# A change to a kernel

A Trainium2 kernel in Tile. Each change is traced through the code before it is run; then its result is given, and at the end why.

## The inputs

From the reference program:

~~~python
D_MODEL = 1024
BATCH = 1
SEQ = 256
DEPTH = 2
GRID_W = 64
CTX_LEN = 256
N_MIXERS = 2
N_ATTN_LAYERS = (DEPTH + 1) // 2
N_HGRN_LAYERS = DEPTH // 2
EPS = 1e-6
HEAD_DIM = 64
N_HEADS = D_MODEL // HEAD_DIM
N_KV_HEADS = 4
GROUP = N_HEADS // N_KV_HEADS
WINDOW = 128
BLOCK = 128
ROPE_THETA = 10000.0
ATTN_IN_W = (N_HEADS + 2 * N_KV_HEADS) * HEAD_DIM
HG_EXPAND = 128
HG_HEADS = D_MODEL // HG_EXPAND
HG_DK = HG_EXPAND
HG_DV = D_MODEL // HG_HEADS
HG_DF = HG_HEADS * HG_DK
HG_CHUNK = 32
HG_SPLITS = [HG_DF, 2 * HG_DF, 3 * HG_DF, 3 * HG_DF + D_MODEL]
HG_IN_W = 3 * HG_DF + 2 * D_MODEL
D_FF = 2816
CONV_W = 3
SWA_HEADS = 8
SWA_KV_HEADS = 2
SWA_HEAD_DIM = 64
SWA_WINDOW = 128
SWA_BLOCK = 128
GLA_HEADS = 4
GLA_DK = D_MODEL // 2 // GLA_HEADS
GLA_DV = D_MODEL // GLA_HEADS
GLA_GATE_RANK = 16
GLA_TAU = 16.0
GLA_CHUNK = 64
SWA_Q_W = SWA_HEADS * SWA_HEAD_DIM
SWA_KV_W = SWA_KV_HEADS * SWA_HEAD_DIM
GLA_K_W = GLA_HEADS * GLA_DK
GLA_V_W = GLA_HEADS * GLA_DV
def setup_inputs(seed=0):
    out = dict(first_inputs(seed))
    for name, value in second_inputs(seed + 1).items():
        if name != "x":
            out[name + "_2"] = value
    return out
def setup_inputs(seed=0):
    import zlib
    import numpy as np
    out = dict(_drawn_inputs(seed))
    spreads = {}
    factors = {'norm1_g': 3.311,
     'attn_q_gain': 8.0,
     'attn_k_gain': 8.0,
     'attn_sink': 8.0,
     'hgrn_o_gain': 4.027,
     'hgrn_lb_logits': 4.58,
     'ffn_conv_b': 7.127,
     'ffn1_norm_2': 4.309,
     'mix_norm_2': 3.1,
     'swa_q_norm_2': 8.0,
     'swa_k_norm_2': 8.0,
     'swa_sinks_2': 58.551,
     'gla_gate_bias_2': 3.032,
     'gla_out_norm_2': 6.448,
     'ffn2_norm_2': 5.189}
    for name, (base, spread) in spreads.items():
        noise = np.random.default_rng([zlib.crc32(name.encode()), seed]).standard_normal(out[name].shape)
        drawn = base * np.exp(spread * noise) if base else spread * noise
        out[name] = __import__('jax').numpy.asarray(drawn.astype(out[name].dtype))
    for name, factor in factors.items():
        out[name] = (out[name] * factor).astype(out[name].dtype)
    return out
~~~

## The kernel

This version passes the check below. Parts that the changes do not touch are left out, as marked.

~~~python
from contextlib import ExitStack
import numpy as np
import concourse.bacc as bacc
import concourse.bass as bass
import concourse.tile as tile
from concourse import mybir
from concourse.bass_utils import run_bass_kernel_spmd
F32 = mybir.dt.float32
F32R = mybir.dt.float32r
BF16 = mybir.dt.bfloat16
I32 = mybir.dt.int32
U8 = mybir.dt.uint8
# ... lines 13 to 15 left out
P = 128
D = 1024
T = 256
FF = 2816
NF = FF // P
EPS = 1e-6
NEG = -float(2 ** 100)
HALF = 1024
MAGIC = float(0x5F3759DF)
PHASES = ("l0", "l1", "s0", "s1")
LOW = [0, 1, 2, 3, 8, 9, 10, 11]
HIGH = [4, 5, 6, 7, 12, 13, 14, 15]
HEAD_COLS = np.concatenate([np.r_[LOW[c] * 64:LOW[c] * 64 + 64, HIGH[c] * 64:HIGH[c] * 64 + 64] for c in range(8)])
SWA_COLS = np.concatenate([np.r_[c * 64:c * 64 + 64, (4 + c) * 64:(4 + c) * 64 + 64] for c in range(4)])
VEC = [("ada_b", 96), ("norm1_g", 16), ("norm2_g", 16), ("conv_w", 132), ("conv_b", 44), ("q_gain", 1), ("k_gain", 1),
       ("o_gain", 1), ("lb", 16), ("ffn1_norm", 16), ("mix_norm", 16), ("ffn2_norm", 16), ("swa_q", 2), ("swa_k", 2),
       ("gla_bias", 8), ("gla_norm", 16), ("sink", 16), ("swa_sink", 16)]
VOFF = {}
NVEC = 0
# ... lines 35 to 41 stand in the diff
    COFF[_n] = NCST
    NCST += _w
WIDE = ("mm", "ax")
NARROW = ("mm",)
LEVELS = [1, 2, 4, 8, 16, 32, 64]
def constants():
    c = np.zeros((P, NCST), np.float32)
    def put(name, a):
        c[:a.shape[0], COFF[name]:COFF[name] + a.shape[1]] = a
    put("ident", np.eye(P, dtype=np.float32))
    pa = np.zeros((P, P), np.float32)
    pr = np.zeros((P, P), np.float32)
    for p in range(P):
        if (p % 32) < 16:
            pa[p + 16, p] = -1.0
        else:
            pa[p - 16, p] = 1.0
        if (p % 64) < 32:
            pr[p + 32, p] = -1.0
        else:
            pr[p - 32, p] = 1.0
    hs = np.zeros((P, 2), np.float32)
    hs[:64, 0] = 1.0
# ... lines 65 to 70 stand in the diff
    put("mlt", np.where(j < i, NEG, 0.0).astype(np.float32))
    put("mle", np.where(j <= i, NEG, 0.0).astype(np.float32))
    t = np.arange(T)
    d = np.arange(P) % 64
    inv = (np.float32(10000.0) ** (-np.arange(16, dtype=np.float32) / np.float32(16))).astype(np.float32)
    pos = np.where((d < 32)[:, None], (t // 64)[None, :], (t % 64)[None, :]).astype(np.float32)
    ang = pos * inv[d % 16][:, None]
    ra = np.concatenate([pa, np.cos(ang), np.sin(ang)], 1).astype(np.float32)
    inv = (np.float32(10000.0) ** (-np.arange(0, 64, 2, dtype=np.float32) / np.float32(64))).astype(np.float32)
    ang = t[None, :].astype(np.float32) * inv[d % 32][:, None]
    rr = np.concatenate([pr, np.cos(ang), np.sin(ang)], 1).astype(np.float32)
    return c, np.stack([ra, rr])
def level_masks():
    m = np.zeros((P, 7, 512), np.float32)
    s = np.arange(P)
    for li, L in enumerate(LEVELS):
        nb = P // (2 * L)
        blk = np.arange(64) // L
# ... lines 89 to 91 left out
    return m.reshape(P, -1)
class Act:
    def __init__(s, b, n, N, name):
        s.N = N
        s.per = 1024 // N
        nt = -(-n // s.per)
        s.h = [b.u4([P, s.per, N], F32R, f"{name}h{i}") for i in range(nt)]
        s.l = [b.u4([P, s.per, N], F32R, f"{name}l{i}") for i in range(nt)]
    def hi(s, k):
        return s.h[k // s.per][:, k % s.per, :]
    def lo(s, k):
        return s.l[k // s.per][:, k % s.per, :]
class Unit:
    pass
class Stream:
    LOOK = 3
    def __init__(s, b, dram):
        s.b, s.dram = b, dram
        s.specs = []
        s.halves = []
        s.raw = None
        s.cur = -1
        s.pos = HALF
# ... lines 115 to 124 stand in the diff
        b.nc.vector.tensor_tensor(out=lo, in0=src, in1=hi.bitcast(F32), op=ALU.subtract)
        s.halves.append((hi, lo))
    def prefetch(s, upto):
        upto = min(upto, 2 * s.dram.shape[0])
        while len(s.halves) < upto:
            s._emit()
    def block(s, spec, n=P):
        if s.pos + n > HALF:
            assert s.pos == HALF
            s.pos = 0
            s.cur += 1
            s.prefetch(s.cur + 1 + s.LOOK)
        hi, lo = s.halves[s.cur]
        r = (hi[:, s.pos:s.pos + n], lo[:, s.pos:s.pos + n])
        s.pos += n
        s.specs.append(spec)
        return r
def cols(i, n=P):
    return slice(i * n, (i + 1) * n)
class Kernel:
    def __init__(s, tc, ctx, a, out, phases=PHASES, taps=None):
        s.tc, s.nc, s.a, s.out, s.phases, s.taps = tc, tc.nc, a, out, phases, taps
        nc = s.nc
        s.cp = ctx.enter_context(tc.tile_pool(name="cp", bufs=1))
        s.wp = ctx.enter_context(tc.tile_pool(name="wp", bufs=2))
        s.up = ctx.enter_context(tc.tile_pool(name="up", bufs=2))
        s.pp = ctx.enter_context(tc.tile_pool(name="pp", bufs=4, space=bass.MemoryType.PSUM))
        s.ws = Stream(s, a["wst"])
        s.uid = 0
        s.mmi = 0
        s.mmseq = WIDE
        s.bg = []
        s.sides = []
    def tick(s, n=1):
        for _ in range(n):
            while s.bg:
                try:
                    next(s.bg[0])
# ... lines 163 to 165 left out
    def side(s, g):
        s.sides.append(g)
    def step(s, n=1):
        for _ in range(n):
            for g in list(s.sides):
                try:
                    next(g)
# ... lines 173 to 180 left out
    def nm(s, x):
        s.uid += 1
        return f"{x}_{s.uid}"
    def raw(s, name):
        return s.wp.tile([P, 2 * HALF], F32, tag="raw", name=name, bufs=2)
    def u4(s, shape, dt=F32, name="u"):
        return s.up.tile(shape, dt, tag="u4", name=s.nm(name), bufs=20)
    def t2(s, shape, dt=F32, name="t"):
        return s.up.tile(shape, dt, tag="t2", name=s.nm(name), bufs=14)
    def sm(s, n, name="s", dt=F32):
        return s.up.tile([P, n], dt, tag="sm", name=s.nm(name), bufs=24)
    def mm(s, name="mm"):
        s.mmi += 1
        tag = s.mmseq[s.mmi % len(s.mmseq)]
        return s.pp.tile([P, 512], F32, tag=tag, name=s.nm(name), bufs=3 if tag == "mm" else 5)
    def ax(s, name="ax"):
        return s.pp.tile([P, 512], F32, tag="ax", name=s.nm(name), bufs=5)
    def c(s, name, a=0, b=None):
        o = COFF[name]
        w = dict(CST)[name]
        return s.cst[:, o + a:o + (w if b is None else b)]
    def v(s, name, i, n=1):
        return s.vec[:, VOFF[name] + i:VOFF[name] + i + n]
    def ap(s, t, off, dims):
        return bass.AP(tensor=t.tensor, offset=t.offset + off, ap=[t.ap[0]] + [list(d) for d in dims])
    def load(s):
        nc = s.nc
        s.cst = s.cp.tile([P, NCST], F32, name="cst")
        s.vec = s.cp.tile([P, NVEC], F32, name="vec")
        s.msk = s.cp.tile([P, 7 * 512], U8, name="msk")
        s.XC = s.cp.tile([P, 8, 512], F32, name="XC")
        s.S = s.cp.tile([P, 8, 32], F32, name="S")
        s.mod = s.cp.tile([P, 2, 48, 2], F32, name="mod")
        s.s1 = s.cp.tile([P, 2, 16, 2], F32, name="s1")
        s.identr = s.cp.tile([P, P], F32R, name="identr")
        s.mskr = s.cp.tile([P, 3, P], F32R, name="mskr")
        s.lbt = s.cp.tile([P, 2, 8], F32, name="lbt")
# ... lines 218 to 227 stand in the diff
        for i, m in enumerate(("mgt", "mlt", "mle")):
            nc.vector.tensor_copy(s.mskr[:, i, :], s.c(m))
    def load_late(s):
        nc = s.nc
        for i in range(7):
            m = s.t2([P, 512], name="mk")
            nc.scalar.dma_start(out=m, in_=s.a["msk"][:, cols(i, 512)])
            nc.gpsimd.tensor_copy(s.msk[:, cols(i, 512)], m)
    def lower_bound(s):
# ... lines 237 to 241 left out
        nc.vector.tensor_tensor(out=e[:, 0:8], in0=l0, in1=mx, op=ALU.subtract)
        nc.vector.tensor_tensor(out=e[:, 8:16], in0=l1, in1=mx, op=ALU.subtract)
        nc.scalar.activation(e, e, AF.Exp)
        r = s.sm(8)
        nc.vector.tensor_tensor(out=r, in0=e[:, 0:8], in1=e[:, 8:16], op=ALU.add)
        nc.vector.reciprocal(r, r)
        p0 = s.sm(8)
        p1 = s.sm(8)
        nc.vector.tensor_tensor(out=p0, in0=e[:, 0:8], in1=r, op=ALU.mult)
        nc.vector.tensor_tensor(out=p1, in0=e[:, 8:16], in1=r, op=ALU.mult)
        nc.vector.tensor_tensor(out=p1, in0=p0, in1=p1, op=ALU.add)
        nc.vector.tensor_tensor(out=s.lbt[:, 0, :], in0=p1, in1=p0, op=ALU.subtract)
# ... lines 254 to 281 stand in the diff
        out = s.mod[:, l, g * 16:(g + 1) * 16, :].rearrange("p (j b) t -> p j b t", b=4)
        in0 = s.ap(pt, 0, [[32, 4], [128, 4], [1, 2]])
# ... lines 284 to 292 stand in the diff
        s.nc.vector.scalar_tensor_tensor(s.s1[:, l, which * 8:which * 8 + 8, :], s.mod[:, l, base:base + 8, :], 1.0,
                                         s.ap(gain, 0, [[1, 8], [0, 2]]), ALU.add, ALU.mult)
    def ada_vec(s, l):
        nc = s.nc
        sb = [s.u4([P, 1024], name="sb") for _ in range(2)]
        for st in range(2):
            nc.sync.dma_start(out=sb[st], in_=s.a["cb"][:, st])
            nc.scalar.activation(sb[st], sb[st], AF.Silu)
        for i in range(24):
            w = s.raw(s.nm("adav"))
            nc.sync.dma_start(out=w, in_=s.a["adat"][i])
            for j in range(2):
                for st in range(2):
                    junk = s.t2([P, 1024], BF16, name="junk")
                    nc.vector.scalar_tensor_tensor(junk, w[:, cols(j, 1024)], 1.0, sb[st], ALU.mult, ALU.mult,
                                                   accum_out=s.mod[:, l, 2 * i + j, st:st + 1])
            yield
        m = s.mod[:, l]
        nc.vector.tensor_tensor(out=m, in0=m, in1=s.ap(s.v("ada_b", l * 48, 48), 0, [[1, 48], [0, 2]]), op=ALU.add)
        s.ada_gain(l, 0)
        s.ada_gain(l, 1)
        yield
    def rsqrt(s, src, n, mul, add):
        nc = s.nc
        a, y, t = s.sm(n), s.sm(n), s.sm(n)
        nc.vector.tensor_scalar(a, src, mul, add, ALU.mult, ALU.add)
        nc.vector.tensor_scalar(y.bitcast(I32), a.bitcast(I32), -0.5, MAGIC, ALU.mult, ALU.add)
        for _ in range(3):
            nc.vector.tensor_tensor(out=t, in0=y, in1=y, op=ALU.mult)
            nc.vector.scalar_tensor_tensor(t, t, -0.5, a, ALU.mult, ALU.mult)
            nc.vector.scalar_tensor_tensor(y, t, 1.5, y, ALU.add, ALU.mult)
        return y
    def xstat(s, m, c0, N):
        nc = s.nc
        x = s.XC[:, m, c0:c0 + N]
        if m == 0:
            s.sqs = s.t2([P, N], name="sqs")
            nc.scalar.activation(s.sqs, x, AF.Square)
        else:
            q = s.t2([P, N], name="sq")
            nc.scalar.activation(q, x, AF.Square)
            nc.vector.tensor_tensor(out=s.sqs, in0=s.sqs, in1=q, op=ALU.add)
    def xgain(s, m, gain):
        nc = s.nc
        x = s.XC[:, m, :T]
        if gain[0] == "shift":
            l = gain[1]
            if m == 0:
                s.xg = Act(s, 8, T + 2, "xg")
                for h, lo in zip(s.xg.h, s.xg.l):
                    i = 3 * s.xg.h.index(h)
                    n = min(3, 8 - i)
                    b = s.mod[:, l, 24 + i:24 + i + n, :]
                    nc.scalar.copy(h[:, 0:n, T:T + 2], b)
                    nc.vector.tensor_tensor(out=lo[:, 0:n, T:T + 2], in0=b, in1=h[:, 0:n, T:T + 2].bitcast(F32), op=ALU.subtract)
            g = s.s1[:, l, 8 + m, 0:1]
        else:
            if m == 0:
                s.xg = Act(s, 8, T, "xg")
            g = s.v(gain[0], gain[1] * 8 + m)
        hi, lo = s.xg.hi(m)[:, 0:T], s.xg.lo(m)[:, 0:T]
        nc.scalar.activation(hi, x, AF.Copy, scale=g)
        nc.vector.scalar_tensor_tensor(lo, x, g, hi.bitcast(F32), ALU.mult, ALU.subtract)
    def xdone(s, m, nxt, st=0):
        if nxt is None:
            return
        if nxt[0] == "mod":
# ... lines 360 to 362 left out
        s.xstat(m, st * T, T)
    def xmod(s, m, st, l, which):
        if m == 0 and st == 0:
            s.xs = [s.u4([P, 2, 512], name="xs") for _ in range(4)]
        s.nc.gpsimd.tensor_scalar(s.xs[m // 2][:, m % 2, cols(st, T)], s.XC[:, m, cols(st, T)],
                                  s.s1[:, l, which * 8 + m, st:st + 1], None, ALU.mult)
    def colsum(s, sqs, N):
        ps = s.ax("ss")
        for t in range(N // P):
            s.nc.tensor.matmul(ps[:, t:t + 1], sqs[:, cols(t)], s.c("one", 0, 1), start=True, stop=True)
        return ps
    def rowbc(s, r, nt, ps):
        for t in range(nt):
            s.nc.tensor.matmul(ps[:, cols(t)], r[:, t:t + 1].to_broadcast([P, P]), s.c("ident"), start=True, stop=True)
    def headbc(s, r, nt, stride, o, ps):
        for t in range(nt):
            for hd in range(2):
                i = t * stride + o + hd
                s.nc.tensor.matmul(ps[64 * hd:64 * hd + 64, cols(t)], r[:, i:i + 1].to_broadcast([P, 64]), s.c("ident"),
                                   start=True, stop=True, tile_position=(0, 64 * hd))
    def norm_mod(s, sqs, l, which, st):
        nc = s.nc
        r = s.rsqrt(s.colsum(sqs, T)[:, 0:2], 2, 1.0 / D, EPS)
        yield
        ps = s.ax("rb")
        s.rowbc(r, 2, ps)
        if st == 0:
            s.h = Act(s, 8, 512, "h")
        sh = 0 if which == 0 else 24
        for k in range(8):
            t = s.t2([P, T], name="nt")
            nc.vector.tensor_tensor(out=t, in0=ps[:, :T], in1=s.xs[k // 2][:, k % 2, cols(st, T)], op=ALU.mult)
            b = s.mod[:, l, sh + k, st:st + 1]
            hi, lo = s.h.hi(k)[:, cols(st, T)], s.h.lo(k)[:, cols(st, T)]
            nc.scalar.activation(hi, t, AF.Identity, bias=b)
            nc.vector.scalar_tensor_tensor(lo, t, b, hi.bitcast(F32), ALU.add, ALU.subtract)
        yield
    def by_stream(s, wb, act, l, gidx, nxt, ns, pre=()):
        for st in range(ns):
            for m in range(8):
                ps = pre[m] if m < len(pre) else s.lin(wb(m), act, T, o=st * T)
                x = s.XC[:, m, cols(st, T)]
                s.nc.vector.scalar_tensor_tensor(x, ps[:, :T], s.mod[:, l, gidx + m, st:st + 1], x, ALU.mult, ALU.add)
                s.xdone(m, nxt, st)
                s.step()
            if nxt is not None and nxt[0] == "mod":
                s.side(s.norm_mod(s.sqs, nxt[1], nxt[2], st))
    def lin_late(s, wb, act, n):
        pss = [s.mm() for _ in range(2)]
        for m, ps in enumerate(pss):
            for k, w in enumerate(wb(m, range(n - 1))):
                s.mm3(ps[:, :T], w, act, k, T, k == 0, False)
        for m, ps in enumerate(pss):
            s.mm3(ps[:, :T], wb(m, [n - 1])[0], act, n - 1, T, False, True)
        return pss
    def lin_streams(s, wbs, act):
        pss = [s.mm() for _ in wbs]
        n = len(wbs[0])
        for ps, wb in zip(pss, wbs):
            for i in range(n):
                s.mm3(ps[:, :T], wb[i], act, i, T, i == 0, i == n - 1)
            s.step()
        s.flush()
        for i in range(n):
# ... lines 427 to 451 stand in the diff
    def norm_second_bc(s, r):
        nc = s.nc
        ps = s.ax("rb")
        s.rowbc(r, 2, ps)
        rb = s.up.tile([P, T], F32, tag="rb", name=s.nm("rb"), bufs=2)
        nc.vector.tensor_copy(rb, ps[:, :T])
        return rb
    def mm3(s, ps, w, act, k, N, first, last, o=0):
        t = s.nc.tensor
        hi, lo = act.hi(k)[:, o:o + N], act.lo(k)[:, o:o + N]
        t.matmul(ps, w[0], hi, start=first, stop=False)
        t.matmul(ps, w[0], lo, start=False, stop=False)
        t.matmul(ps, w[1], hi, start=False, stop=last)
    def mm3t(s, ps, w, act, k, tt, first, last):
        t = s.nc.tensor
        hi, lo = act.hi(k)[:, cols(tt)], act.lo(k)[:, cols(tt)]
        t.matmul(ps, hi, w[0], start=first, stop=False)
        t.matmul(ps, hi, w[1], start=False, stop=False)
        t.matmul(ps, lo, w[0], start=False, stop=last)
    def wblocks(s, name, l, m, ks, rows=None):
        return [s.ws.block((name, l, cols(k) if rows is None else rows[cols(k)], m)) for k in ks]
    def lin(s, wb, act, N, o=0):
        ps = s.mm()
        n = len(wb)
# ... lines 476 to 509 stand in the diff
            for t in range(4):
                nc.tensor.matmul(ss[:, t * 4 + 2 * c:t * 4 + 2 * c + 2], sq[:, cols(t)], s.c("hsel"), start=True, stop=True)
        rk = s.rsqrt(ss[:, 0:16], 16, 1.0 / 64, EPS)
# ... lines 513 to 521 stand in the diff
            nc.vector.tensor_tensor(out=kT[c], in0=rb, in1=kT[c], op=ALU.mult)
            s.rope(kT[c][:, 0:T])
            for hd in range(2):
                r, ro = s.hrow(hd), s.hrow(1 - hd)
                k = kT[c][r, :]
                nc.scalar.copy(kh[hd][r, c, :], k)
                nc.vector.tensor_tensor(out=kl[r, c, :], in0=k, in1=kh[hd][r, c, :].bitcast(F32), op=ALU.subtract)
                nc.vector.tensor_copy(kh[hd][ro, c, :], k)
        kk = kh, kl
        o = Act(s, 8, 512, "o")
        s.mmseq = NARROW
        sink = lambda c: s.v("sink", 2 * c, 2)
        aq = s.attn_q(pq, 512, s.v("q_gain", 0), sink(0), True)
        qq = next(aq)
        px = []
        for c in range(9):
# ... lines 538 to 540 left out
            pv = s.attn_pv0(c - 1, prev, vt, o) if c > 0 else iter(())
            if c == 0:
                next(aq)
            if c < 7:
                ps = s.mm()
                wb = s.wblocks("attn_w_in", 0, qcol(c + 1), range(8))
                for k in range(4):
                    s.mm3(ps, wb[k], h, k, 512, k == 0, False)
            next(sc, None)
            next(pv, None)
            s.tick()
            if c < 7:
                for k in range(4, 8):
                    s.mm3(ps, wb[k], h, k, 512, False, k == 7)
                aq = s.attn_q(ps, 512, s.v("q_gain", 0), sink(c + 1), True)
                qq = next(aq)
            next(pv, None)
            next(sc, None)
            s.tick()
            if c < 7:
                next(aq)
            next(pv, None)
            next(sc, None)
        s.drain()
        s.mmseq = WIDE
        s.by_stream(lambda m: s.wblocks("attn_w_out", 0, cols(m), range(8), HEAD_COLS), o, 0, 16, ("mod", 0, 1), 2)
    def rope_load(s, i):
        s.rt = s.cp.tile([P, 640], F32, tag="rt", name=s.nm("rt"))
        s.nc.scalar.dma_start(out=s.rt, in_=s.a["rope"][i])
    def rope(s, x):
        nc = s.nc
        pr = s.ax("rope")
# ... lines 573 to 576 left out
        nc.vector.tensor_tensor(out=x, in0=t[:, 0, :], in1=t[:, 1, :], op=ALU.add)
    def hrow(s, hd):
        return slice(64 * hd, 64 * hd + 64)
    def attn_q(s, ps, N, gain, sink, parts=False):
        nc = s.nc
        nt = N // P
        sq = s.t2([P, N], name="sqq")
        nc.scalar.activation(sq, ps[:, :N], AF.Square)
        q = s.t2([P, N], name="qg")
        nc.scalar.activation(q, ps[:, :N], AF.Copy, scale=gain)
# ... lines 587 to 589 left out
        ss = s.ax("ssq")
        for t in range(nt):
            nc.tensor.matmul(ss[:, 2 * t:2 * t + 2], sq[:, cols(t)], s.c("hsel"), start=True, stop=True)
        r.scl = s.rsqrt(ss[:, 0:2 * nt], 2 * nt, 1.0, 64 * EPS)
        r.nscl = s.sm(2 * nt)
# ... lines 595 to 598 left out
        if parts:
            r.hl = [s.t2([P, N], F32R, name="qhl") for _ in range(2)]
            for hd in range(2):
                a, b = s.hrow(hd), s.hrow(1 - hd)
                nc.scalar.copy(r.hl[hd][a, :], q[a, :])
                nc.vector.tensor_tensor(out=r.hl[hd][b, :], in0=q[a, :], in1=r.hl[hd][a, :].bitcast(F32), op=ALU.subtract)
        yield
    def softmax(s, pss, t0, nt, W, qq, sink, name):
        nc = s.nc
        scl, nscl, nsink = qq.scl, qq.nscl, qq.nsink
        n = 2 * nt
        mx, nm, es, sm = s.sm(n), s.sm(n), s.sm(n), s.sm(n)
        for hd in range(2):
            nc.vector.tensor_reduce(out=mx[:, hd * nt:(hd + 1) * nt], in_=pss[hd][:, 0:nt * W].rearrange("p (t w) -> p t w", t=nt),
                                    axis=AX.X, op=ALU.max)
        ps = []
# ... lines 615 to 632 left out
    def attn_scores0(s, c, qq, kk, sink, px):
# ... lines 634 to 641 left out
        for t in range(2):
            pss = [s.ax("sc") for _ in range(2)]
# ... lines 644 to 648 left out
        pss = [s.ax("sc") for _ in range(2)]
# ... lines 650 to 654 left out
    def attn_pv0(s, c, pr, vt, o):
# ... lines 656 to 663 left out
                    nc.tensor.transpose(ptx[:, kt * 256 + t * 128:kt * 256 + t * 128 + 128], px[t][hd][:, 0, cols(kt)], s.c("ident"))
# ... lines 665 to 671 left out
                nc.tensor.transpose(ptc[:, cols(t)], px[t][hd][:, 0, cols(2 + kt)], s.c("ident"))
            for t in range(2):
                nc.tensor.transpose(ptc[:, cols(2 + t)], pc[hd][:, t, cols(kt)], s.c("ident"))
# ... lines 675 to 682 left out
        for kt in range(2):
            for hd in range(2):
                nc.tensor.matmul(po[r[hd], :], vt[:, 2 + kt, vc[hd]], tcs[2 * hd + kt], start=kt == 0, stop=False,
                                 tile_position=(0, 64 * hd))
        for kt in range(2):
            for hd in range(2):
                nc.tensor.matmul(po[r[hd], 0:256], vt[:, kt, vc[hd]], tx[hd][:, cols(kt, 256)], start=False, stop=kt == 1,
                                 tile_position=(0, 64 * hd))
        s.split(o.hi(c), o.lo(c), po)
        yield
    def ffn_first(s, l, h, ns, nxt):
        nc = s.nc
        N = T * ns
        up = lambda m: (s.wblocks("ffn_w_up", l, cols(m), range(8)), s.wblocks("ffn_w_up", l, cols(NF + m), range(8)))
        parts = [range(0, 8), range(8, 15), range(15, 22)] if ns == 2 else [range(22)]
        rb = None
        for pi, part in enumerate(parts):
            hid = Act(s, len(part), N, "hid")
            pre = {}
            last = pi == len(parts) - 1
            for i, m in enumerate(part):
# ... lines 704 to 708 left out
                else:
# ... lines 710 to 714 left out
                    if m == 0:
                        rb = s.norm_second_bc(r)
# ... lines 717 to 752 left out
    def hgrn(s, h):
        nc = s.nc
        W = "hgrn_w_in"
        s.mmseq = NARROW
        oT = [s.u4([P, 4, T], name="oT") for _ in range(2)]
        units = [Unit() for _ in range(4)]
        for _ in s.hgrn_proj(units[0], 0, h):
# ... lines 760 to 775 left out
        s.mmseq = WIDE
# ... lines 777 to 794 left out
    def hgrn_proj(s, r, u, h):
        nc = s.nc
        W = "hgrn_w_in"
# ... lines 798 to 803 left out
        wb = lambda d, hh: s.wblocks(W, 0, cols(8 + (1 - d) * 8 + 2 * u + hh), range(8))
# ... lines 805 to 820 left out
        pss = [s.mm() if i < 3 else s.ax() for i in range(4)]
# ... lines 822 to 827 left out
        for i, ps in enumerate(pss):
# ... lines 829 to 840 left out
    def hgrn_act2(s, r, u):
# ... lines 842 to 847 left out
        for t in (r.Gc, r.U):
            for hh in range(2):
                hd = 2 * u + hh
                nc.scalar.activation(t[:, :, hh, :], t[:, :, hh, :], AF.Ln, scale=s.lbt[:, 1, hd:hd + 1],
                                     bias=s.lbt[:, 0, hd:hd + 1])
    def hgrn_levels(s, r, u):
# ... lines 854 to 861 left out
        one = s.c("one", 0, 1).to_broadcast([P, T - 1])
# ... lines 863 to 888 left out
        for i in range(4):
            hh, tt = i // 2, i % 2
# ... lines 891 to 908 left out
    def hgrn_out(s, r, oT):
# ... lines 910 to 936 left out
            nc.tensor.matmul(ss[:, i:i + 1], sq[:, i // 2, cols(i % 2)], s.c("one", 0, 1), start=True, stop=True)
        rs = s.rsqrt(ss[:, 0:4], 4, 1.0 / 128, EPS)
        yield
        rb = s.ax("rbo")
# ... lines 941 to 943 left out
    def level_mm_hgrn(s, E, L, li, Ad):
# ... lines 945 to 947 left out
        for i in range(8):
            d, hh, tt = i // 4, (i // 2) % 2, i % 2
# ... lines 950 to 955 left out
    def ffn_second(s, names, l, nxt):
# ... lines 957 to 959 left out
        rb = None
        st = {}
        def finish(m, pg, pu):
            t = s.t2([P, T], name="gt")
            nc.vector.tensor_tensor(out=t, in0=pg[:, :T], in1=st["rb"], op=ALU.mult)
# ... lines 965 to 977 left out
                nc.vector.tensor_scalar(rh, st["rb"], 0.5, None, ALU.mult)
# ... lines 979 to 986 left out
    def mix(s, l, nxt):
        nc = s.nc
        W = "w_in_2"
# ... lines 990 to 992 left out
        lin = lambda base, m: s.lin(s.wblocks(W, l, cc(base, m), range(8)), h, T)
# ... lines 994 to 1000 left out
        s.mmseq = NARROW
# ... lines 1002 to 1007 left out
        pk = [lin(kb0, 0)]
        r = s.norm_second()
        pk.append(lin(kb0, 1))
        rb = s.norm_second_bc(r)
# ... lines 1012 to 1048 left out
        pv = lin(va0, 0)
# ... lines 1050 to 1055 left out
        for c in range(4):
            pq = s.lin(s.wblocks(W, l, qa0 + SWA_COLS[cols(c)], range(8)), h, T)
# ... lines 1058 to 1062 left out
            if c == 0:
                pt = s.ax("svp")
                for tt in range(2):
                    nc.tensor.transpose(pt[:, cols(tt)], vT[:, cols(tt)], s.c("ident"))
                nc.scalar.copy(sw.vt, pt[:, :T].rearrange("p (a b) -> p a b", a=2))
            s.step()
        for hf in range(2):
            pss = [s.mm() for _ in range(2)]
# ... lines 1071 to 1091 left out
        s.mmseq = WIDE
# ... lines 1093 to 1118 left out
    def gla_levels(s, r, K, U, V, q):
# ... lines 1120 to 1133 left out
        for hf in range(2):
            pd = s.ax("gpd")
            for i in range(4):
                hh, tt = 2 * hf + i // 2, i % 2
# ... lines 1138 to 1142 left out
        for li, L in enumerate(LEVELS + [128]):
# ... lines 1144 to 1147 left out
            if L < 128:
                nb = 64 // L
                for i in range(8):
                    hh, tt = i // 2, i % 2
                    nc.tensor.matmul(pl[:, cols(i, 64)], E[:, hh, cols(tt)], s.ap(E, hh * 256 + tt * 128 + L, [[2 * L, nb], [1, L]]),
                                     start=True, stop=True)
                xx = 4 * nb
# ... lines 1155 to 1163 left out
    def gla_out(s, r, vb, ob):
        nc = s.nc
        Ad, Ac = r.Ad, r.Ac
        sqs = []
        rs = []
        for i in range(7):
            if i < 4:
# ... lines 1171 to 1173 left out
                for j in range(2):
                    po = s.ax("gpo")
                    vc = slice(hh * 256 + j * 128, hh * 256 + j * 128 + 128)
# ... lines 1177 to 1182 left out
            if 1 <= i < 5:
                sq = sqs[i - 1]
                ss = s.ax("ssb")
                for tt in range(2):
                    for j in range(2):
                        nc.tensor.matmul(ss[:, tt:tt + 1], sq[:, j, cols(tt)], s.c("one", 0, 1), start=j == 0, stop=j == 1)
                rs.append(s.rsqrt(ss[:, 0:2], 2, 1.0 / 256, EPS))
            if 2 <= i < 6:
                hh = i - 2
                ps = s.ax("rbb")
                s.rowbc(rs[hh], 2, ps)
# ... lines 1194 to 1196 left out
    def swa_k(s, sw, l, ps, rb):
        nc = s.nc
        kT = sw.kT = s.t2([P, T], name="skT")
        nc.vector.tensor_tensor(out=kT, in0=ps[:, :T], in1=rb, op=ALU.mult)
# ... lines 1201 to 1203 left out
        ss = s.ax("ssk")
        for t in range(2):
            nc.tensor.matmul(ss[:, 2 * t:2 * t + 2], sq[:, cols(t)], s.c("hsel"), start=True, stop=True)
        rk = s.rsqrt(ss[:, 0:4], 4, 1.0 / 64, EPS)
        yield
        pb = s.ax("rbk")
# ... lines 1210 to 1227 left out
    def swa_scores(s, sw, c, g, l, qq, px):
# ... lines 1229 to 1231 left out
        W = 128 * (g + 1)
        pss = [s.ax("sc") for _ in range(2)]
        for hd in range(2):
            rr = slice(64 * hd, 64 * hd + 64)
            nc.tensor.matmul(pss[hd][:, 0:W], q[rr, cols(g)], kT[rr, 0:W], start=True, stop=False)
            if g == 1:
                nc.tensor.matmul(pss[hd][:, 0:128], s.identr, s.mskr[:, 2, :], start=False, stop=False)
            nc.tensor.matmul(pss[hd][:, W - 128:W], s.identr, s.mskr[:, 0, :], start=False, stop=True)
        px[c, g] = s.softmax(pss, g, 1, W, qq, sink, "p0")
    def swa_pt(s, px, c):
# ... lines 1242 to 1244 left out
        for hd in range(2):
            pt = s.ax("spt")
            nc.tensor.transpose(pt[:, 0:128], p0[hd][:, 0, :], s.c("ident"))
            nc.tensor.transpose(pt[:, 128:256], p1[hd][:, 0, 0:128], s.c("ident"))
            nc.tensor.transpose(pt[:, 256:384], p1[hd][:, 0, 128:256], s.c("ident"))
            t = s.t2([P, 384], name="stx")
            nc.scalar.copy(t, pt[:, 0:384])
            tx.append(t)
        return tx
    def swa_pv(s, sw, c, tx, o):
        nc = s.nc
        po = s.ax("spo")
        r = [slice(64 * hd, 64 * hd + 64) for hd in range(2)]
        for hd in range(2):
            nc.tensor.matmul(po[r[hd], 0:256], sw.vt[:, 0, r[hd]], tx[hd][:, 0:256], start=True, stop=False, tile_position=(0, 64 * hd))
        for hd in range(2):
            nc.tensor.matmul(po[r[hd], 128:256], sw.vt[:, 1, r[hd]], tx[hd][:, 256:384], start=False, stop=True,
                             tile_position=(0, 64 * hd))
        s.split(o.hi(c), o.lo(c), po[:, :T])
    def build(s):
        nc = s.nc
        ph = s.phases
# ... lines 1267 to 1285 stand in the diff
                s.bg = [s.ada_vec(1)]
            s.ffn_first(0, s.h, 2, ("mod", 1, 0) if "l1" in ph else None)
        else:
            s.load_late()
            s.lower_bound()
        if "l1" in ph:
            if "l0" not in ph:
                s.bg = [s.ada_vec(1)]
                s.drain()
                for st in range(2):
                    for m in range(8):
                        s.xdone(m, ("mod", 1, 0), st)
                    s.side(s.norm_mod(s.sqs, 1, 0, st))
# ... lines 1299 to 1302 left out
        else:
            if "s0" in ph or "s1" in ph:
# ... lines 1305 to 1307 left out
        if "s0" in ph or "s1" in ph:
            s.rope_load(1)
        for l in range(2):
# ... lines 1311 to 1314 left out
            s.ffn_second(("ffn2_w_gate_2", "ffn2_w_up_2", "ffn2_w_down_2"), l, ("ffn1_norm", 1) if l == 0 and "s1" in ph else None)
        for i in range(4):
            nc.sync.dma_start(out=s.out[:, 2 * i:2 * i + 2, :], in_=s.XC[:, 2 * i:2 * i + 2, 0:s.out.shape[2]])
def feat(a):
    a = np.asarray(a)
    return np.ascontiguousarray(a.reshape(-1, P).T)
def layout(inp):
    g = {k: np.asarray(v) for k, v in inp.items()}
    x = np.concatenate([g["x"][0], g["ctx"][0]], 0).T
# ... lines 1324 to 1330 stand in the diff
    arr["cb"] = np.ascontiguousarray(np.broadcast_to(cc[None], (P, 2, D)))
    two = lambda a: np.concatenate([a, a], 0)
    sink = g["attn_sink"][0][np.array([[LOW[c], HIGH[c]] for c in range(8)]).reshape(-1)]
    ssink = g["swa_sinks_2"][:, np.array([[c, 4 + c] for c in range(4)]).reshape(-1)].reshape(-1)
    parts = {
        "ada_b": feat(g["ada_b"]), "norm1_g": feat(g["norm1_g"]), "norm2_g": feat(g["norm2_g"]),
        "conv_w": feat(g["ffn_conv_w"]), "conv_b": feat(g["ffn_conv_b"]),
        "q_gain": two(g["attn_q_gain"].T), "k_gain": two(g["attn_k_gain"].T), "o_gain": g["hgrn_o_gain"].T,
        "lb": feat(g["hgrn_lb_logits"]), "ffn1_norm": feat(g["ffn1_norm_2"]), "mix_norm": feat(g["mix_norm_2"]),
# ... lines 1340 to 1343 left out
    arr["vec"] = np.ascontiguousarray(np.concatenate([parts[n] for n, _ in VEC], 1))
    assert arr["vec"].shape == (P, NVEC)
    arr["cst"], arr["rope"] = constants()
    arr["msk"] = level_masks()
    arr["gw"] = np.ascontiguousarray(g["gla_w_gate_2"].transpose(1, 0, 2))
    glr = g["w_in_2"][:, :, 3840:3856]
    arr["glr"] = np.ascontiguousarray(glr.reshape(2, 8, P, 16).transpose(0, 2, 1, 3))
    return arr, g
def pack(specs, g, nch):
    buf = np.zeros((nch, P, 2 * HALF), np.float32)
    pos = 0
    for name, l, rows, c in specs:
        w = g[name][l][rows]
        w = w[:, c]
        n = w.shape[1]
        ch, o = divmod(pos, 2 * HALF)
        buf[ch, :, o:o + n] = w
# ... lines 1361 to 1367 stand in the diff
    a = {}
    for k, sh in SHAPES.items():
        a[k] = nc.dram_tensor(f"in_{k}_dram", sh, F32, kind="ExternalInput").ap()
    a["wst"] = nc.dram_tensor("in_wst_dram", (nchunk, P, 2 * HALF), F32, kind="ExternalInput").ap()
    out = nc.dram_tensor("out_0_dram", (P, 8, width), F32, kind="ExternalOutput").ap()
    with tile.TileContext(nc) as tc, ExitStack() as ctx:
        k = Kernel(tc, ctx, a, out, phases)
        k.build()
    return nc, k.ws.specs
def kernel(**inputs):
    nc, specs = build()
    arr, g = layout(inputs)
    arr["wst"] = pack(specs, g, NCHUNK)
    r = run_bass_kernel_spmd(nc, [{f"in_{k}_dram": v for k, v in arr.items()}], core_ids=[0])
    o = np.asarray(r.results[0]["out_0_dram"])
    return np.ascontiguousarray(o.transpose(2, 1, 0).reshape(1, T, D))
~~~

## The check

Each version is built for the chip and then run in the instruction-level simulator with its race detector on. The run must end, and the outputs must be finite and agree with the reference within bounds. A version can fail by a data race, a semaphore race, a deadlock, NaN or inf, wrong values, a read of memory that it has not written, or a refusal by the build. The simulator fills memory that was never written with NaN and refuses most reads of bytes that still belong to an earlier tile. Tile gives a tile its slot at its first write; tiles of one tag take their slots in the order in which the code first writes them, while other ready work may be reordered; a deadlock over slots is found when the kernel is built.

## Change 1, to the kernel above

~~~diff
--- before.py
+++ after.py
@@ -35,7 +35,7 @@
 for _n, _w in VEC:
     VOFF[_n] = NVEC
     NVEC += _w
-CST = [("ident", 128), ("hsel", 2), ("one", 2), ("mgt", 128), ("mlt", 128), ("mle", 128)]
+CST = [("ident", 128), ("hsel", 2), ("one", 2), ("sel", 2), ("mgt", 128), ("mlt", 128), ("mle", 128)]
 COFF = {}
 NCST = 0
 for _n, _w in CST:
@@ -65,6 +65,10 @@
     hs[64:, 1] = 1.0
     put("hsel", hs)
     put("one", np.ones((P, 2), np.float32))
+    sel = np.zeros((P, 2), np.float32)
+    for g in range(2):
+        sel[g::32, g] = 1.0
+    put("sel", sel)
     i = np.arange(P)[:, None]
     j = np.arange(P)[None, :]
     put("mgt", np.where(j > i, NEG, 0.0).astype(np.float32))
@@ -115,10 +119,14 @@
     def _emit(s):
         b = s.b
         i = len(s.halves)
+        part = slice((i % 2) * HALF, (i % 2 + 1) * HALF)
         if i % 2 == 0:
             s.raw = b.raw(f"raw{i}")
+        if i < 4:
+            b.nc.sync.dma_start(out=s.raw[:, part], in_=s.dram[i // 2][:, part])
+        elif i % 2 == 0:
             b.nc.sync.dma_start(out=s.raw, in_=s.dram[i // 2])
-        src = s.raw[:, (i % 2) * HALF:(i % 2 + 1) * HALF]
+        src = s.raw[:, part]
         hi = b.wp.tile([P, HALF], F32R, tag="whi", name=f"whi{i}", bufs=5)
         lo = b.wp.tile([P, HALF], F32R, tag="wlo", name=f"wlo{i}", bufs=5)
         b.nc.scalar.copy(hi, src)
@@ -218,10 +226,10 @@
         s.eps = s.cp.tile([P, 1], F32, name="epst")
         c2 = s.cp.tile([P, 8, 2], F32, name="c2")
         nc.sync.dma_start(out=c2, in_=s.a["c"])
-        nc.sync.dma_start(out=s.XC[:, 0:4], in_=s.a["x"][:, 0:4])
-        nc.sync.dma_start(out=s.XC[:, 4:8], in_=s.a["x"][:, 4:8])
+        for i in range(4):
+            nc.sync.dma_start(out=s.XC[:, 2 * i:2 * i + 2], in_=s.a["x"][:, 2 * i:2 * i + 2])
+        nc.scalar.dma_start(out=s.cst, in_=s.a["cst"])
         nc.scalar.dma_start(out=s.vec, in_=s.a["vec"])
-        nc.scalar.dma_start(out=s.cst, in_=s.a["cst"])
         nc.gpsimd.memset(s.S, 0.0)
         nc.scalar.activation(s.S[:, :, 0:2], c2, AF.Silu)
         nc.vector.tensor_copy(s.identr, s.c("ident"))
@@ -254,28 +262,17 @@
         nc.vector.tensor_scalar(s.lbt[:, 1, :], s.lbt[:, 0, :], -1.0, 1.0, ALU.mult, ALU.add)
     def ada(s, l, g):
         nc = s.nc
-        if g == 0:
-            w0 = [s.u4([P, 1024], name="adah") for _ in range(16)]
-            for i in range(16):
-                nc.sync.dma_start(out=w0[i], in_=s.a["ada"][cols(i // 2), cols(i % 2, 1024)])
-            yield
-        ps = s.ax("ada") if g == 0 else s.mm("ada")
+        ps = s.mm("ada")
         for k in range(8):
-            if g == 0:
-                w2 = w0[2 * k:2 * k + 2]
-                ws = [w2[j // 2][:, cols(j % 2, 512)] for j in range(4)]
-            else:
-                w = s.raw(s.nm("adaw"))
-                nc.sync.dma_start(out=w, in_=s.a["ada"][cols(k), g * 2048:(g + 1) * 2048])
-                ws = [w[:, cols(j, 512)] for j in range(4)]
+            w = s.raw(s.nm("adaw"))
+            nc.sync.dma_start(out=w, in_=s.a["ada"][cols(k), cols(g - 1, 2048)])
             for j in range(4):
-                nc.tensor.matmul(ps[32 * j:32 * j + 32, :], s.S[:, k, :], ws[j], start=k == 0, stop=k == 7,
+                nc.tensor.matmul(ps[32 * j:32 * j + 32, :], s.S[:, k, :], w[:, cols(j, 512)], start=k == 0, stop=k == 7,
                                  tile_position=(0, 32 * j))
             yield
         sb = s.t2([P, 512], name="adas")
         nc.vector.tensor_copy(sb, ps)
-        if g:
-            yield
+        yield
         pt = s.ax("adat")
         for b in range(4):
             nc.tensor.transpose(pt[:, cols(b)], sb[:, cols(b)], s.c("ident"))
@@ -284,9 +281,69 @@
         ab = s.v("ada_b", l * 48 + g * 16, 16)
         in1 = s.ap(ab, 0, [[4, 4], [1, 4], [0, 2]])
         nc.vector.tensor_tensor(out=out, in0=in0, in1=in1, op=ALU.add)
-        if g != 1:
-            s.ada_gain(l, g // 2)
-        yield
+        if g == 2:
+            s.ada_gain(l, 1)
+        yield
+    def start(s):
+        nc = s.nc
+        s.mmseq = NARROW
+        wa = []
+        for k in range(8):
+            wa.append([s.u4([P, 1024], name="adah") for _ in range(2)])
+            for i in range(2):
+                nc.sync.dma_start(out=wa[k][i], in_=s.a["ada0"][k, i])
+            if k % 2 == 0:
+                s.ws.prefetch(k // 2 + 1)
+        for m in range(8):
+            s.xstat(m, 0, 512)
+        r = s.rsqrt(s.colsum(s.sqs, 512)[:, 0:4], 4, 1.0 / D, EPS)
+        rb = s.ax("rb")
+        s.rowbc(r, 4, rb)
+        xs = [s.u4([P, 2, 512], name="xs") for _ in range(4)]
+        h = Act(s, 8, 512, "h")
+        sb = {}
+        def ada_mm(k):
+            ps = s.mm("ada")
+            for i in range(8):
+                j = i % 4
+                nc.tensor.matmul(ps[32 * j:32 * j + 32, :T], s.S[:, i, :], wa[k][i // 4][:, cols(j, T)], start=i < 4, stop=i >= 4,
+                                 tile_position=(0, 32 * j))
+            sb[k] = s.t2([P, T], name="adas")
+            nc.vector.tensor_copy(sb[k], ps[:, :T])
+        def ada_sel(k):
+            pt = s.ax("adat")
+            for b in range(2):
+                nc.tensor.matmul(pt[:, 2 * b:2 * b + 2], sb[k][:, cols(b)], s.c("sel"), start=True, stop=True)
+            mod, s1 = s.mod[:, 0], s.s1[:, 0]
+            nc.vector.tensor_tensor(out=s.ap(mod, 2 * k, [[16, 2], [1, 2]]), in0=s.ap(pt, 0, [[2, 2], [1, 2]]),
+                                    in1=s.ap(s.v("ada_b", k), 0, [[8, 2], [0, 2]]), op=ALU.add)
+            nc.vector.tensor_scalar(s1[:, k, :], mod[:, 8 + k, :], 1.0, s.v("norm1_g", k), ALU.add, ALU.mult)
+            x = xs[k // 2][:, k % 2, :]
+            nc.vector.tensor_tensor(out=x, in0=rb, in1=s.XC[:, k, :], op=ALU.mult)
+            for st in range(2):
+                xx = x[:, cols(st, T)]
+                g, b = s1[:, k, st:st + 1], mod[:, k, st:st + 1]
+                nc.scalar.activation(h.hi(k)[:, cols(st, T)], xx, AF.Identity, scale=g, bias=b)
+                nc.vector.tensor_scalar(xx, xx, g, b, ALU.mult, ALU.add)
+            nc.vector.tensor_tensor(out=h.lo(k), in0=x, in1=h.hi(k).bitcast(F32), op=ALU.subtract)
+        ada_mm(0)
+        ada_sel(0)
+        pk = [s.mm() for _ in range(2)]
+        pv = [s.ax("v") for _ in range(4)]
+        for k in range(8):
+            if k < 7:
+                ada_mm(k + 1)
+            first, last = k == 0, k == 7
+            for c in range(2):
+                w = s.ws.block(("attn_w_in", 0, cols(k), slice(1024 + c * 128, 1152 + c * 128)))
+                s.mm3(pk[c], w, h, k, 512, first, last)
+            if k < 7:
+                ada_sel(k + 1)
+            w = s.ws.block(("attn_w_in", 0, cols(k), slice(1280, 1536)), 256)
+            for i in range(4):
+                s.mm3t(pv[i][:, :256], w, h, k, i, first, last)
+        s.mmseq = WIDE
+        return h, pk, pv
     def ada_gain(s, l, which):
         base = 32 if which else 8
         gain = s.v("norm2_g" if which else "norm1_g", l * 8, 8)
@@ -427,25 +484,6 @@
             for ps, wb in zip(pss, wbs):
                 s.mm3(ps[:, T:2 * T], wb[i], act, i, T, i == 0, i == n - 1, T)
         return pss
-    def norm_start(s, l, which, N):
-        nc = s.nc
-        nt = N // P
-        r = s.rsqrt(s.colsum(s.sqs, N)[:, 0:nt], nt, 1.0 / D, EPS)
-        ps = s.ax("rb")
-        s.rowbc(r, nt, ps)
-        s.xs = [s.u4([P, 2, N], name="xs") for _ in range(4)]
-        for k in range(8):
-            nc.vector.tensor_tensor(out=s.xs[k // 2][:, k % 2, :], in0=ps[:, :N], in1=s.XC[:, k, :N], op=ALU.mult)
-        yield
-        h = Act(s, 8, N, "h")
-        for k in range(8):
-            for st in range(N // T):
-                x = s.xs[k // 2][:, k % 2, cols(st, T)]
-                nc.scalar.activation(h.hi(k)[:, cols(st, T)], x, AF.Identity, scale=s.s1[:, l, which * 8 + k, st:st + 1],
-                                     bias=s.mod[:, l, k, st:st + 1])
-                nc.vector.tensor_scalar(x, x, s.s1[:, l, which * 8 + k, st:st + 1], s.mod[:, l, k, st:st + 1], ALU.mult, ALU.add)
-            nc.vector.tensor_tensor(out=h.lo(k), in0=s.xs[k // 2][:, k % 2, :], in1=h.hi(k).bitcast(F32), op=ALU.subtract)
-        yield h
     def norm_second(s):
         r = s.rsqrt(s.colsum(s.sqs, T)[:, 0:2], 2, 1.0 / D, EPS)
         return r
@@ -476,34 +514,16 @@
         for i, w in enumerate(wb):
             s.mm3(ps[:, :N], w, act, i, N, i == 0, i == n - 1, o)
         return ps
-    def lin_group(s, wbs, act, N):
-        pss = [s.mm() for _ in wbs]
-        n = len(wbs[0])
-        for i in range(n):
-            for ps, wb in zip(pss, wbs):
-                s.mm3(ps[:, :N], wb[i], act, i, N, i == 0, i == n - 1)
-        return pss
-    def lin_tok(s, name, l, csel, n, act, tiles):
-        pss = [s.mm() if i < 3 else s.ax() for i in range(len(tiles))]
-        for k in range(8):
-            w = s.ws.block((name, l, cols(k), csel), n)
-            for i, tt in enumerate(tiles):
-                s.mm3t(pss[i][:, :n], w, act, k, tt, k == 0, k == 7)
-        return pss
     def split(s, hi, lo, src):
         s.nc.scalar.copy(hi, src)
         s.nc.vector.tensor_tensor(out=lo, in0=src, in1=hi.bitcast(F32), op=ALU.subtract)
-    def attention0(s, h):
+    def attention0(s, h, pk, pv):
         nc = s.nc
         ident = s.c("ident")
         qcol = lambda c: HEAD_COLS[cols(c)]
-        kcol = lambda c: 1024 + np.arange(c * 128, c * 128 + 128)
-        wk = [s.wblocks("attn_w_in", 0, kcol(c), range(8)) for c in range(2)]
-        wq = s.wblocks("attn_w_in", 0, qcol(0), range(8))
-        pk0, pk1, pq = s.lin_group(wk + [wq], h, 512)
         kT = [s.t2([P, 512], name="kT") for _ in range(2)]
         ss = s.ax("ssk")
-        for c, ps in enumerate((pk0, pk1)):
+        for c, ps in enumerate(pk):
             sq = s.t2([P, 512], name="sqk")
             nc.scalar.activation(sq, ps, AF.Square)
             nc.scalar.activation(kT[c], ps, AF.Copy, scale=s.v("k_gain", 0))
@@ -513,9 +533,9 @@
         kh = [s.up.tile([P, 2, 512], F32R, tag="E", name=s.nm("kh"), bufs=2) for _ in range(2)]
         kl = s.u4([P, 2, 512], F32R, name="kl")
         vt = s.u4([P, 4, 256], name="vt")
-        pv = s.lin_tok("attn_w_in", 0, slice(1280, 1536), 256, h, range(4))
         for i, ps in enumerate(pv):
             nc.scalar.copy(vt[:, i, :], ps[:, :256])
+        pq = s.lin(s.wblocks("attn_w_in", 0, qcol(0), range(8)), h, 512)
         for c in range(2):
             rb = s.ax("rbk")
             s.headbc(rk, 4, 4, 2 * c, rb)
@@ -1267,19 +1287,10 @@
         s.load()
         n2 = {"l0": None, "l1": None}
         if "l0" in ph:
+            h, pk, pv = s.start()
             s.rope_load(0)
-            for m in range(8):
-                s.xstat(m, 0, 512)
-            ada = s.ada(0, 0)
-            next(ada)
-            nrm = s.norm_start(0, 0, 512)
-            next(nrm)
-            for _ in ada:
-                pass
-            s.ws.prefetch(3)
-            h = next(nrm)
             s.bg = [s.ada(0, 1), s.ada(0, 2)]
-            s.attention0(h)
+            s.attention0(h, pk, pv)
             s.load_late()
             s.lower_bound()
             if "l1" in ph:
@@ -1324,7 +1335,9 @@
     arr = {}
     arr["x"] = np.ascontiguousarray(x.reshape(8, P, 512).transpose(1, 0, 2))
     arr["c"] = np.ascontiguousarray(np.stack([feat(g["c"][0]), feat(g["c_ctx"])], 2))
-    arr["ada"] = np.ascontiguousarray(g["ada_w"][0])
+    arr["ada"] = np.ascontiguousarray(g["ada_w"][0][:, 2 * D:])
+    w0 = g["ada_w"][0][:, :2 * D].reshape(2, 4, P, 2, 8, P)
+    arr["ada0"] = np.ascontiguousarray(w0.transpose(4, 0, 2, 1, 3, 5).reshape(8, 2, P, 1024))
     wt = g["ada_w"][1].T.reshape(24, 2, P, D)
     arr["adat"] = np.ascontiguousarray(wt.transpose(0, 2, 1, 3).reshape(24, P, 2 * D))
     cc = np.stack([g["c"][0], g["c_ctx"]])
@@ -1361,7 +1374,7 @@
         pos += n
     return buf
 NCHUNK = 306
-SHAPES = {"x": (P, 8, 512), "c": (P, 8, 2), "ada": (D, 6 * D), "adat": (24, P, 2 * D), "cb": (P, 2, D), "vec": (P, NVEC), "cst": (P, NCST), "msk": (P, 7 * 512),
+SHAPES = {"x": (P, 8, 512), "c": (P, 8, 2), "ada": (D, 4 * D), "ada0": (8, 2, P, 1024), "adat": (24, P, 2 * D), "cb": (P, 2, D), "vec": (P, NVEC), "cst": (P, NCST), "msk": (P, 7 * 512),
           "rope": (2, P, 640), "gw": (16, 2, 512), "glr": (2, P, 8, 16)}
 def build(phases=PHASES, nchunk=NCHUNK, width=T):
     nc = bacc.Bacc("TRN2", target_bir_lowering=False, num_devices=1)
~~~

### Trace

1. The hunks in order.
 - CST: adds "sel" (2 columns); `constants()` fills rows g, 32+g, 64+g, 96+g.
 - `_emit`: halves 0 to 3 get their own DMA into half of a "raw" tile; later raws keep one DMA.
 - `load`: XC in four DMAs; cst is queued before vec.
 - `ada`: the g == 0 path goes; "ada" is indexed by g-1 and the first gain is no longer made here.
 - `start`: new. Tags "u4" (20), "t2" (14), "sm", PSUM "mm" (3) and "ax" (5); writes mod, s1, xs, h, pk, pv.
 - `norm_start`, `lin_group`, `lin_tok` go; `attention0` takes pk and pv, and pq moves after the V copies.
 - `build` calls `start`; `layout` and SHAPES split ada into "ada" (4D columns) and "ada0" (8, 2, P, 1024).

2. The ada0 layout. `reshape(2, 4, P, 2, 8, P)` makes row = (a, j, p) and column = (w, k, q). `transpose(4, 0, 2, 1, 3, 5)` gives (k, a, p, j, w, q), so tile `wa[k][a]` has, at columns 256j to 256j+255, row block 4a+j, shift columns then scale columns of block k. `ada_mm` uses `s.S[:, i, :]` with `wa[k][i // 4][:, cols(j, T)]`, where i = 4a+j. The indices agree. For later chunks, g=1 reads columns 0 to 2047 of the trimmed array, originally 2048 to 4095; g=2 the rest.

3. Does the accumulation in `ada_mm` lose bits? For i = 0..3, `start=i < 4` opens quadrant j; i = 4..7 adds in the same quadrant. The Trainium skill's PSUM page says first_mm clears the bank only on the written quadrants, so the four groups are separate. All 128 partitions by 256 columns are written before `tensor_copy(sb[k], ps[:, :T])`, since S holds 32 columns and was memset.

4. Does "sel" sum correctly? `pt[:, 2b:2b+2] = sb[:, cols(b)].T @ sel` adds rows 32j+t over j, giving stream t. b=0 is shift, b=1 scale. The second start clears the first group's bits but not its data, and nothing accumulates there. The write to mod is at 2k+16b+t, that is block 8b+k; the bias is at k+8b. s1 gets (1+scale)*norm1_g. Those are the values that the old chunk and `ada_gain(l, 0)` made. Closed.

5. The weight stream. Per k two blocks of 128 and one of 256 make 512; a half of 1024 holds two k, so position 1024 is met exactly and the assert holds. After k=7, 4096 columns, as 16*128 + 8*256 made before; the total for NCHUNK is unchanged. `_emit` for i = 0..3 fills each half before its copies; i = 4 loads a whole raw and i = 5 reads its second half. Prefetch to 4 stays within five whi slots. Closed.

6. PSUM "mm" under `s.mmseq = NARROW`. First writes: ada(0), then in trip k=0 ada(1), pk0, pk1, then ada(2) and so on. pk0 and pk1 hold two banks to the attention; each ada bank is freed by its copy. Three slots suffice.

7. PSUM "ax", five slots. First writes in code order: "ss" by colsum; "rb" by rowbc; adat(0) in `ada_sel(0)`; trip k=0: adat(1) in `ada_sel(1)`, then pv0 to pv3 by `mm3t`; trip k=1: adat(2) in `ada_sel(2)`. By then ss, adat(0) and adat(1) can be free. pv0 to pv3 hold four slots until `s.mm3t(pv[i][:, :256], w, h, k, i, first, last)` at k=7 and the copies to vt. rb holds the fifth until its last read, `in0=rb` in `ada_sel(7)`. So adat(2) needs rb released.

8. Can rb be released first? Its readers are `nc.vector.tensor_tensor(out=x, in0=rb, in1=s.XC[:, k, :], op=ALU.mult)` for k = 0..7. None of them reads adat or mod, so as data all eight are ready once rb and XC are. Ready work may be reordered, so code order on VectorE does not alone make a cycle. The question is whether their outputs xs can get their slots.

9. "u4" first writes in code order. 16 wa tiles by DMA. Then `ada_sel(0)`: xs[0], h.h[0], h.l[0]; `ada_sel(1)` uses the same tiles, as `Act(s, 8, 512, "h")` has per = 2. Then `ada_sel(2)`: xs[1], h.h[1], h.l[1]; `ada_sel(4)`: xs[2], h.h[2], h.l[2]; `ada_sel(6)`: xs[3], h.h[3], h.l[3]. The tile() calls place all xs before h, but slots go by first write.
 The multiplies for k=2 and k=3 can run: xs[1] is next after h.l[0], and its 20th slot exists (16+3+1). The multiply for k=4 first writes xs[2], which comes after h.h[1] and h.l[1] in the tag's order.

10. What writes h.h[1] first? `nc.scalar.activation(h.hi(k)[:, cols(st, T)], xx, AF.Identity, scale=g, bias=b)` with k=2, where g and b are `s1[:, 2]` and `mod[:, 2]`, computed from pt of `ada_sel(2)`, that is adat(2).
 The circle: adat(2) waits for rb's bank; rb's release waits for the multiplies k=4..7; the k=4 multiply needs xs[2], which may be first written only after h.h[1]; h.h[1] needs adat(2). Could a pv bank open it? pv is released only after h at k=7, farther along the same chain. Could adat(2) come before pv? The pv first writes at k=0 precede it in the tag's order, and need only h block 0, which is ready. Nothing else holds or returns an "ax" bank here.

11. The remaining places. `tensor_scalar` on xx has two fp32 pointer scalars and SBUF operands; the rb multiply has one PSUM input. `attention0` itself gets all its K and V from pk and pv. XC is fully loaded by the four slices of two. sel adds 8 bytes per partition. None of these fails before the circle.

12. Weighed: the arithmetic and layout hold. The bank budget of "ax" is six live tiles, rb, four pv and one adat, against five slots, and the only way to free rb early is closed by the u4 order. This does not depend on the schedule. The forecast is a deadlock over slots found when the kernel is built, around `ada_sel(2)`.

Verdict before the run: it deadlocks (chance of passing: 6 in 100).

### Result

The version deadlocked.

~~~text
DeadlockException: Deadlock detected!
Tile rt_1313_11313 (needed by I-11314, InstDMACopy from kernel.py::589) is waiting for a slot of tag 'rt' of pool 'cp' (bufs=1); all of that tag's slots are held by rt_72_547.
Tile adat_56_290 (needed by I-291, InstMatmult from kernel.py::316) is waiting for a slot of tag 'ax' of pool 'pp' (bufs=5); all of that tag's slots are held by rb_29_188, v_47_229, v_48_230, v_49_231, v_50_232.
Tile whi6_496 (needed by I-498, InstTensorCopy from kernel.py::132) is waiting for a slot of tag 'whi' of pool 'wp' (bufs=5); all of that tag's slots are held by whi1_111, whi2_125, whi3_138, whi4_326, whi5_410.
Tile adaw_122_754 (needed by I-755, InstDMACopy from kernel.py::268) is waiting for a slot of tag 'raw' of pool 'wp' (bufs=2); all of that tag's slots are held by raw6_494, raw8_709.
If the tiles on a line above must be live at the same time, raise bufs= for their tag or give some of them another tag.
  line 1391, in kernel: nc, specs = build()
  line 1386, in build: with tile.TileContext(nc) as tc, ExitStack() as ctx:
~~~

## Trying a fix

Steps 7 to 10 already hold this fault. In the message `adat_56_290` waits for tag `ax`, bufs=5, whose slots are `rb_29_188`, `v_47_229`, `v_48_230`, `v_49_231` and `v_50_232`: the six-against-five circle at `ada_sel(2)`. A repair can release rb's bank independently of h, here by keeping the broadcast in SBUF.

~~~diff
--- before.py
+++ after.py
@@ -298,6 +298,8 @@
             s.xstat(m, 0, 512)
         r = s.rsqrt(s.colsum(s.sqs, 512)[:, 0:4], 4, 1.0 / D, EPS)
-        rb = s.ax("rb")
-        s.rowbc(r, 4, rb)
+        ps = s.ax("rb")
+        s.rowbc(r, 4, ps)
+        rb = s.t2([P, 512], name="rbs")
+        nc.vector.tensor_copy(rb, ps)
         xs = [s.u4([P, 2, 512], name="xs") for _ in range(4)]
         h = Act(s, 8, 512, "h")
~~~

The bank called rb now depends only on one copy, so `ax` holds four pv tiles and one adat, exactly five. The copy takes one of fourteen `t2` slots until `ada_sel(7)`; the `adas` tiles beside it are each released by their `sel` matmuls, so no new circle forms. In `u4`, `wa` tiles free in order as h and xs grow. The main risk is a second fault in the handover to `attention0`, where left-out lines hide some `ax` and `t2` uses. Chance of passing: 86 in 100.

The patched version passed the check.

The run confirms that a copy of the broadcast in SBUF breaks the circle and that no other fault then fails the check; nothing was run on a chip. The patch cures the fault for the check. It gives up no part of the change and adds no order between trips, but costs one VectorE copy and a "t2" slot held to `ada_sel(7)`. Neither the layout nor the half-chunk hunk was tested alone. Releasing rb's bank independently of h is one way to open the circle, not the only one that the rule leaves: it is enough that `adat` of `ada_sel(2)` need not wait for that bank.

## Why change 1 failed

The stated rule decides the case: tiles of one tag are first written in code order, so a free "u4" slot does not let `xs[2]` pass ahead of `h.h[1]`, and bufs=5 bounds the "ax" banks. The kernel before the change was protected because `norm_start` had all eight multiplies by the broadcast in the code before the first write of `h`, so every `xs` tile came before `h` in the order of the tag. The waits on "whi", "raw" and "rt" are likely downstream.

On a chip. The build stops while the instructions are being ordered, so no program exists and nothing reaches a chip.

The trace in hindsight. The forecast was right. Steps 7 to 10 decided it. Recounted, the 16 `wa` tiles plus `xs[0]`, `h.h[0]`, `h.l[0]` and `xs[1]` make 20, and `ada_mm(0)` to `ada_mm(2)`, which can all run, give six `wa` slots back, so the block on `xs[2]` is order, not space; the message lists no "u4" wait, which fits. The patched version leaves that order alone and lets the bank go before it matters. It keeps the layout, the selection sums and the half-chunk loads of steps 2 to 5, so those doubts are settled as far as the check goes.

To carry over. When the reads of a tile are spread over the trips of a loop, count the slots of its tag that are held across the trips. Then check whether its later readers first write tiles that the code order of their own tag puts behind work that waits for a slot of the first tag.
